# A change to a kernel

A Trainium2 kernel in Tile. Each change is traced through the code before it is run; then its result is given, and at the end why.

## The inputs

From the reference program:

~~~python
D_MODEL = 1024
BATCH = 1
SEQ = 256
DEPTH = 2
N_MIXERS = 2
SB_HEADS = 16
SB_HEAD_DIM = D_MODEL // SB_HEADS
Q_BLOCK = 128
D_RNN = (D_MODEL * 5) // 4
LRU_BLOCKS = 10
LRU_BLOCK_W = D_RNN // LRU_BLOCKS
CONV_W = 4
LRU_C = 8.0
D_FF = ((8 * D_MODEL // 3 + 127) // 128) * 128
N_SUB = 3
MACARON_W = 0.5
EPS = 1e-6
N_SB_LAYERS = (DEPTH + 1) // 2
N_LRU_LAYERS = DEPTH // 2
kernel_name = "hybrid_stickbreak_rglru_macaron_adaln"
_drawn_inputs = setup_inputs
def setup_inputs(seed: int = 0) -> dict:
    key = jax.random.key(seed)
    ks = jax.random.split(key, 24)
    D = D_MODEL
    f32 = jnp.float32
    nrm = lambda k, shape, s: jax.random.normal(k, shape, f32) * s
    x = nrm(ks[0], (BATCH, SEQ, D), 1.0)
    c = nrm(ks[1], (BATCH, D), 1.0)
    mod_w = nrm(ks[2], (DEPTH, D, N_SUB * 3 * D), 0.2 * D ** -0.5)
    mod_b = nrm(ks[3], (DEPTH, N_SUB * 3 * D), 0.05)
    norm_g = 1.0 + nrm(ks[4], (DEPTH, N_SUB, D), 0.02)
    ffn_w_gu = nrm(ks[5], (DEPTH, 2, D, 2 * D_FF), D ** -0.5)
    ffn_w_down = nrm(ks[6], (DEPTH, 2, D_FF, D), D_FF ** -0.5)
    sb_w_qkv = nrm(ks[7], (N_SB_LAYERS, D, 3 * D), D ** -0.5)
    sb_w_o = nrm(ks[8], (N_SB_LAYERS, D, D), D ** -0.5)
    lru_w_in = nrm(ks[9], (N_LRU_LAYERS, D, 2 * D_RNN), D ** -0.5)
    lru_conv_w = nrm(ks[10], (N_LRU_LAYERS, CONV_W, D_RNN), CONV_W ** -0.5)
    lru_conv_b = nrm(ks[11], (N_LRU_LAYERS, D_RNN), 0.02)
    lru_w_r = nrm(ks[12], (N_LRU_LAYERS, LRU_BLOCKS, LRU_BLOCK_W, LRU_BLOCK_W), LRU_BLOCK_W ** -0.5)
    lru_b_r = nrm(ks[13], (N_LRU_LAYERS, D_RNN), 0.1)
    lru_w_i = nrm(ks[14], (N_LRU_LAYERS, LRU_BLOCKS, LRU_BLOCK_W, LRU_BLOCK_W), LRU_BLOCK_W ** -0.5)
    lru_b_i = nrm(ks[15], (N_LRU_LAYERS, D_RNN), 0.1)
    a_c = jax.random.uniform(ks[16], (N_LRU_LAYERS, D_RNN), f32, 0.9, 0.999)
    a0 = a_c ** (1.0 / LRU_C)
    lru_lambda = jnp.log(a0) - jnp.log1p(-a0)
    lru_w_out = nrm(ks[17], (N_LRU_LAYERS, D_RNN, D), D_RNN ** -0.5)
    final_norm_g = 1.0 + nrm(ks[18], (D,), 0.02)
    return {"x": x, "c": c, "mod_w": mod_w, "mod_b": mod_b, "norm_g": norm_g,
            "ffn_w_gu": ffn_w_gu, "ffn_w_down": ffn_w_down,
            "sb_w_qkv": sb_w_qkv, "sb_w_o": sb_w_o,
            "lru_w_in": lru_w_in, "lru_conv_w": lru_conv_w, "lru_conv_b": lru_conv_b,
            "lru_w_r": lru_w_r, "lru_b_r": lru_b_r, "lru_w_i": lru_w_i, "lru_b_i": lru_b_i,
            "lru_lambda": lru_lambda, "lru_w_out": lru_w_out, "final_norm_g": final_norm_g}
def setup_inputs(seed=0):
    import zlib
    import numpy as np
    out = dict(_drawn_inputs(seed))
    spreads = {}
    factors = {'lru_b_r': 8.0, 'lru_b_i': 3.405, 'final_norm_g': 2.909}
    for name, (base, spread) in spreads.items():
        noise = np.random.default_rng([zlib.crc32(name.encode()), seed]).standard_normal(out[name].shape)
        drawn = base * np.exp(spread * noise) if base else spread * noise
        out[name] = __import__('jax').numpy.asarray(drawn.astype(out[name].dtype))
    for name, factor in factors.items():
        out[name] = (out[name] * factor).astype(out[name].dtype)
    return out
~~~

## The kernel

This version passes the check below. Parts that the changes do not touch are left out, as marked.

~~~python
from contextlib import ExitStack
import concourse.bass as bass
import concourse.tile as tile
from concourse import mybir
from concourse._compat import with_exitstack
F32 = mybir.dt.float32
F32R = mybir.dt.float32r
BF16 = mybir.dt.bfloat16
AF = mybir.ActivationFunctionType
ALU = mybir.AluOpType
PSUM = bass.MemoryType.PSUM
P = 128
T = 256
TX = T + 2
D = 1024
KD = D // P
DFF = 2816
NF = DFF // P
DR = 1280
NR = DR // P
NB = NR // 2
S = 384
EPS = 1e-6
NEG = -1e30
LRU_C = 8.0
MAC = 0.5
CH = 2048
HALF = 1024
SQ = 8
NFIRST = 2
LAT0, RATE0, RATE = 950.0, 390.0, 360.0
SMALL = (1, 7)
NA = 2
HXPAD, HKPAD, ARPAD = 112, 16, 176
KICKS = (2, 3, 7, 9, 11, 15, 19)
OFF_NG = 0
OFF_MB = OFF_NG + 6 * KD
OFF_FG = OFF_MB + 2 * 9 * KD
OFF_CW = OFF_FG + KD
OFF_CB = OFF_CW + 4 * NR
OFF_BR = OFF_CB + NR
OFF_BI = OFF_BR + NR
OFF_LAM = OFF_BI + NR
NPAR = OFF_LAM + NR
NP0 = OFF_MB + 3 * KD
TABLES = {
    "silu": "silu_and_others",
    "sqrt": "sqrt_and_others",
    "lnexp": "natural_log_exp_and_others",
    "sig": "sigmoid_and_others",
    "exp": "exp_and_others",
    "gelu": "gelu_apprx_tanh_and_others",
}
TABLE_NS = 1283.0
CELL = P
LOOK, MARGIN = 6, 500.0
class Space:
    def __init__(self, name, cells, view, prev=()):
        self.name, self.cells, self.view, self.prev = name, cells, view, prev
        self.queue, self.head, self.live = [], 0, 0
        self.exclusive = False
        self.last = 0.0
        self.free = [0.0] * cells
    def fit(self, n):
        best = None
        for a in range(self.cells - n + 1):
            part = self.free[a : a + n]
            if None in part:
                continue
            t = max(part)
            if best is None or t < best[0]:
                best = (t, a)
        return best
    def drained(self):
        return self.head == len(self.queue) and self.live == 0
class Buf:
    def __init__(self, space=None, n=1, ap=None, name=""):
        self.space, self.n, self.fixed, self.name = space, n, ap, name
        self.at, self.uses, self.hist, self.all, self.users = None, 0, {}, [], []
    def __call__(self):
        return self.fixed if self.fixed is not None else self.space.view(self.at, self.n)
class Op:
    __slots__ = ("eng", "cost", "fn", "deps", "succ", "left", "ready", "allocs", "bufs", "table", "prio", "nominal",
                 "start", "end", "seq", "soft", "lat")
LAT = {"PE": 230.0, "ACT": 210.0, "DVE": 170.0, "DMA": 3500.0, "POOL": 200.0}
START = {"PE": 1170.0, "DVE": 2840.0, "ACT": 1960.0, "DMA": 1750.0}
SAME = {"PE": 0.0, "ACT": 140.0, "DVE": 60.0, "DMA": 0.0, "POOL": 100.0}
class Program:
    def __init__(self):
        self.ops, self.loads = [], {}
        self.pe = 0.0
    def op(self, eng, cost, fn, r=(), w=(), after=(), table=None, lat=None):
        o = Op()
        o.eng, o.cost, o.fn, o.table, o.lat = eng, cost, fn, table, lat
        o.deps, o.succ, o.allocs, o.seq = {}, [], [], len(self.ops)
        o.nominal = self.pe if eng == "PE" else None
        if eng == "PE":
            self.pe += cost
            self.last_pe = o
        bufs = set()
        for acc, write in ((r, False), (w, True)):
            for b in acc:
                b, part = b if isinstance(b, tuple) else (b, None)
                bufs.add(b)
                if write and b.space is not None and not b.hist:
                    o.allocs.append(b)
                    b.space.queue.append(b)
                parts = list(b.hist) if part is None else [part, None]
                for q in parts:
                    h = b.hist.get(q)
                    if h is None:
                        continue
                    if h[0] is not None:
                        o.deps[h[0]] = True
                    if write:
                        for x in h[1]:
                            o.deps.setdefault(x, False)
                if write:
                    if part is None:
                        b.hist = {None: [o, []]}
                    else:
                        b.hist[part] = [o, []]
                else:
                    b.hist.setdefault(part, [None, []])[1].append(o)
        for x in after:
            o.deps.setdefault(x, False)
        o.deps.pop(o, None)
        for b in bufs:
            b.uses += 1
            b.users.append(o)
            if b.space is not None and b.space.exclusive:
                for x in b.all:
                    if x.eng != eng:
                        o.deps[x] = True
                b.all.append(o)
        o.bufs = bufs
        self.ops.append(o)
        return o
    @staticmethod
    def lag(a, b, data):
        if a.eng == b.eng:
            return SAME[a.eng] if data else 0.0
        return (a.lat or LAT[a.eng]) if data else 100.0
    def schedule(self):
        ops = self.ops
        for o in ops:
            for d, data in o.deps.items():
                d.succ.append((o, data))
        spaces = {b.space for o in ops for b in o.bufs if b.space is not None}
        for o in ops:
            o.soft = []
        for sp in spaces:
            alloc = {b: o for o in ops for b in o.allocs if b.space is sp}
            j, used = 0, 0
            for i, b in enumerate(sp.queue):
                if i:
                    alloc[sp.queue[i - 1]].soft.append((alloc[b], False))
                while j < len(sp.queue) and used + sp.queue[j].n <= sp.cells:
                    used += sp.queue[j].n
                    j += 1
                if j < len(sp.queue):
                    a = alloc[sp.queue[j]]
                    for u in b.users:
                        if u.seq < a.seq:
                            u.soft.append((a, True))
                used -= b.n
        for o in reversed(ops):
            p = o.nominal if o.nominal is not None else self.pe + 1e5
            for s, data in o.succ:
                p = min(p, s.prio - o.cost - self.lag(o, s, data))
            for s, held in o.soft:
                p = min(p, s.prio - (o.cost + 100.0 if held else 0.0))
            o.prio = p
        for o in ops:
            o.left, o.ready = len(o.deps), 0.0
        free = {e: START.get(e, 0.0) for e in LAT}
        cand = {e: [] for e in LAT}
        for o in ops:
            if not o.left:
                cand[o.eng].append(o)
        table = None
        order = []
        busy, gap, loads = 0.0, None, self.loads
        late = 0.0
        queue = {e: sorted((o for o in ops if o.eng == e), key=lambda o: (o.prio, o.seq)) for e in ("ACT", "DVE")}
        head = {e: 0 for e in queue}
        for o in ops:
            o.start = None
        def guess(o, depth):
            t = 0.0
            for d, data in o.deps.items():
                if d.start is not None:
                    t = max(t, d.end + self.lag(d, o, data))
                elif depth == 0:
                    return None
                else:
                    g = guess(d, depth - 1)
                    if g is None:
                        return None
                    t = max(t, max(g, free[d.eng]) + d.cost + self.lag(d, o, data))
            return t
        def wait_for(e, t, o):
            q = queue[e]
            while head[e] < len(q) and q[head[e]].start is not None:
                head[e] += 1
            n, i = 0, head[e]
            slack = o.prio + late - t
            while n < LOOK and i < len(q):
                u = q[i]
                i += 1
                if u.start is not None:
                    continue
                n += 1
                if u is o or u.prio >= o.prio:
                    break
                g = guess(u, 3)
                if g is None or g >= t + o.cost or g <= t:
                    continue
                if u.prio + late - g < o.cost and u.prio + late - g < slack - MARGIN:
                    return g
            return None
        def possible(o):
            t = o.ready
            for b in o.allocs:
                sp = b.space
                if sp.queue[sp.head] is not b:
                    return None
                for q in sp.prev:
                    if not q.drained():
                        return None
                    t = max(t, q.last)
                f = sp.fit(b.n)
                if f is None:
                    return None
                t = max(t, f[0])
            return t
        while len(order) < len(ops):
            best, again = None, False
            for e, c in cand.items():
                ok = []
                for o in c:
                    t = possible(o)
                    if t is not None:
                        ok.append((max(t, free[e]), o))
                if not ok:
                    continue
                t0 = min(t for t, _ in ok) + 60.0
                pick = None
                for t, o in ok:
                    if t > t0:
                        continue
                    p = o.prio
                    if o.table is not None and o.table != table:
                        p += 4000.0
                    if pick is None or (p, o.seq) < pick[:2]:
                        pick = (p, o.seq, t, o)
                if e in queue:
                    g = wait_for(e, pick[2], pick[3])
                    if g is not None:
                        fits = [(o.prio, o.seq, t, o) for t, o in ok
                                if t + o.cost <= g + 100.0 and (o.table is None or o.table == table)]
                        if fits:
                            pick = min(fits, key=lambda v: v[:2])
                        else:
                            free[e] = min(g, pick[2] + 150.0)
                            again = True
                            continue
                if best is None or (pick[2], pick[0]) < best[:2]:
                    best = (pick[2], pick[0], pick[3])
            if best is None and again:
                continue
            if best is None:
                raise RuntimeError("no operation can go on")
            t, _, o = best
            cand[o.eng].remove(o)
            if o.eng == "ACT":
                if t - busy >= TABLE_NS and (gap is None or t - busy > gap[0]):
                    gap = (t - busy, o)
# ... lines 279 to 285 left out
                busy = t + o.cost
            o.start, o.end = t, t + o.cost
            free[o.eng] = o.end
            if o.eng == "PE":
                late = t - o.nominal
            for b in o.allocs:
                sp = b.space
                sp.head += 1
                sp.live += 1
                b.at = sp.fit(b.n)[1]
                for i in range(b.at, b.at + b.n):
                    sp.free[i] = None
            for b in o.bufs:
                b.uses -= 1
                if b.uses == 0 and b.space is not None:
                    sp = b.space
                    sp.live -= 1
                    t = o.end + 120.0 if b.hist else o.end
                    b.rel = max(getattr(b, "rel", 0.0), t)
                    for i in range(b.at, b.at + b.n):
                        sp.free[i] = b.rel
                    sp.last = max(sp.last, b.rel)
                else:
                    b.rel = max(getattr(b, "rel", 0.0), o.end + 120.0)
            for s, data in o.succ:
                s.left -= 1
                s.ready = max(s.ready, o.end + self.lag(o, s, data))
                if not s.left:
                    cand[s.eng].append(s)
            order.append(o)
        return sorted(order, key=lambda o: o.start)
def c_act(n, psum=False, ptr=0):
    return (51.0 if psum else 93.0) + 0.8333 * n + 93.0 * ptr
def c_dve(n):
    return 68.0 + 1.042 * n
def c_mm(n, passes=3):
    return (432.0 if passes == 4 else 114.0 * passes) * max(n, 256) / 256
def c_dma(n, rate=RATE):
    return n * P * 4 / rate + 20.0
@with_exitstack
def trunk(ctx, tc, xT, cb, par, modw, gu0, gu, wdn, qk, wv, wo, win, wri, wout, out):
    nc = tc.nc
    act, dve, pe, pool, sp = nc.scalar, nc.vector, nc.tensor, nc.gpsimd, nc.sync
    ctx.enter_context(tc.manual_schedule())
    pr = Program()
    const = ctx.enter_context(tc.tile_pool(name="const", bufs=1))
    psum = ctx.enter_context(tc.tile_pool(name="ps", bufs=1, space=PSUM))
    def f32(ap):
        return ap.bitcast(F32)
    def ring(name, n, cols, dt=F32, pl=const, pitch=0):
        if pitch:
            whole = pl.tile([P, n * pitch], dt, tag=name, name=name)
            tiles = [whole[:, i * pitch : i * pitch + cols] for i in range(n)]
        else:
            tiles = [pl.tile([P, cols], dt, tag=f"{name}{i}", name=f"{name}{i}") for i in range(n)]
        return Space(name, n, lambda at, _: tiles[at]), tiles
# ... lines 342 to 347 left out
    const.tile([P, HXPAD], F32, tag="pad0", name="pad0")
    hxr, _ = ring("hx", 20, TX, F32R, pitch=320)
    const.tile([P, HKPAD], F32, tag="pad2", name="pad2")
# ... lines 351 to 367 left out
        def view(which):
            def v(at, n):
                enter(k)
                return phase["tiles"][which][:, at * CELL : (at + n) * CELL]
            return v
# ... lines 373 to 376 left out
    def enter(k):
        if phase["now"] == k:
            return
        assert phase["now"] == k - 1
        if phase["stack"] is not None:
            phase["stack"].close()
        st = ExitStack()
        pl = st.enter_context(tc.tile_pool(name=f"ph{k}", bufs=1, reuse_waits="tile"))
        tiles = []
        for n, c, dt in zip("rf", phases[k]["size"], (F32R, F32)):
            tiles.append(pl.tile([P, c * CELL], dt, name=f"arena{n}{k}") if c else None)
        phase.update(tiles=tiles, stack=st, now=k)
    def fixed(name, cols, dt=F32):
        return const.tile([P, cols], dt, tag=name, name=name)
# ... lines 391 to 423 left out
    def col(off, n=1):
        return pars()[:, off : off + n]
# ... lines 426 to 430 left out
    fixed("pad1", ARPAD)
    def dma(dst, src, n, w, after=(), lat=None, rate=RATE):
        return pr.op("DMA", c_dma(n, rate), lambda: sp.dma_start(dst(), src), w=w, after=after, lat=lat)
    def act_dma(dst, src, r, w, lat=2600.0):
        return pr.op("ACT", 60.0, lambda: act.dma_start(dst(), src), r, w, lat=lat)
    def A(o, i, f, n, r, w, table=None, psum=False, ptr=0, after=(), **kw):
        def fn():
            act.activation(o(), i(), f, **{k: (v() if callable(v) else v) for k, v in kw.items()})
        return pr.op("ACT", c_act(n, psum, ptr), fn, r, w, after, table)
    def V(fn, n, r, w, cost=None, ptr=0):
        return pr.op("DVE", cost or c_dve(n) + 62.0 * ptr, fn, r, w)
    def load(src, n, name, chain=None, size=HALF):
        raw = Buf(rawr, name=f"raw_{name}")
# ... lines 444 to 447 left out
        for a in range(0, n, size):
# ... lines 449 to 453 left out
            def fh(h=h, a=a, m=m):
                act.activation(h()[:, :m], raw()[:, a : a + m], AF.Copy)
            def fl(h=h, lo=lo, a=a, m=m):
                dve.tensor_tensor(lo()[:, :m], raw()[:, a : a + m], f32(h()[:, :m]), ALU.subtract)
            pr.op("ACT", c_act(m), fh, [(raw, part)], [h])
            V(fl, m, [(raw, part), h], [lo])
            res.append((h, lo))
        return res
    class Acc:
        def __init__(self, name):
            self.b = Buf(banks, name=name)
            self.started = False
        def group(self, part, o, w, wc, xs, xc, stop, parts=(None,), passes=(0, 1, 2)):
# ... lines 467 to 470 left out
            xh, xl = xs
            def fn():
                seq = ((wh, xh), (wh, xl), (wl, xh))
                for n, i in enumerate(passes):
                    u, v = seq[i]
                    pe.matmul(o(b()), wc(u()), xc(v()), start=start and n == 0, stop=stop and n == len(passes) - 1,
                              skip_group_check=True)
# ... lines 478 to 481 left out
            wr = [(b, part)] + ([(b, "start")] if start else [])
            return pr.op("PE", c_mm(n, len(passes)), fn, rd, wr)
    xs_n = [T]
    def group32(acc, part, o, w, wc, x32, xc, n, stop):
        b = acc.b
        start = not acc.started
        acc.started = True
        wb = w[0] if isinstance(w, tuple) else w
        pr.op("PE", c_mm(n, 4), lambda: pe.matmul(o(b()), wc(wb()), xc(x32()), start=start, stop=stop, skip_group_check=True),
              [w, x32] + ([] if start else [(b, "start")]), [(b, part)] + ([(b, "start")] if start else []))
    def group(acc, part, o, w, wc, xs, xc, n, stop, parts=(None,)):
        xs_n[0] = n
        return acc.group(part, o, w, wc, xs, xc, stop, parts)
    def mod_tile(l, s, w, t, after=(), lat=None, rate=RATE, raw=None):
        m = mraw[l, s, w]
        raw = raw or Buf(modr)
        load_ = dma(raw, modw[l, (s * 3 + w) * KD + t], D, [raw], after, lat, rate)
        def fn():
            dve.scalar_tensor_tensor(raw(), raw(), 1.0, cact(), ALU.mult, ALU.mult, accum_out=m()[:, t : t + 1])
        V(fn, D, [raw, cact], [raw, (m, t)])
        return load_
    def mod_final(l, s, w, t0=0, n=KD):
# ... lines 504 to 521 left out
    def add_square(gen, d):
        if d == 0:
            q = ssq[gen] = Buf(ssqr)
            A(q, x[d], AF.Square, T, [x[d]], [q])
            return
        q = Buf(sqr)
        A(q, x[d], AF.Square, T, [x[d]], [q])
        a = ssq[gen]
        if gen == "end" and d >= KD - 2:
            ssq[gen] = (a if isinstance(a, tuple) else (a,)) + (q,)
        else:
            V(lambda: dve.tensor_tensor(a(), a(), q(), ALU.add), T, [q, a], [a])
    def rstd(gen):
        qs = ssq.pop(gen)
        qs = qs if isinstance(qs, tuple) else (qs,)
        b = Buf(banks)
        for i, q in enumerate(qs):
            pr.op("PE", c_mm(T, 4), lambda i=i, q=q: pe.matmul(b()[:, :T], ones, q(), start=i == 0, stop=i == len(qs) - 1),
                  [q] + [b] * (i > 0), [b])
        r = Buf(rmsr)
        o = Buf(rstr)
        A(r, lambda: b()[:, :T], AF.Ln, T, [b], [r], table="lnexp", psum=True, ptr=1, bias=eps_t, scale=1.0 / D)
        A(o, r, AF.Exp, T, [r], [o], table="lnexp", scale=-0.5)
        return o
    def scaled(gen, d):
        gs, sh = mfin[gen + (1,)], mfin[gen + (0,)]
        hi, lo = Buf(hxr), Buf(hxr)
        gcur.setdefault(gen, []).append((hi, lo))
        c = slice(d, d + 1)
        shc = lambda: sh()[:, c].to_broadcast([P, 2])
        A(lambda: hi()[:, T:], shc, AF.Copy, 2, [(sh, d)], [(hi, 1)])
        V(lambda: dve.tensor_tensor(lo()[:, T:], shc(), f32(hi()[:, T:]), ALU.subtract), 2, [(sh, d), (hi, 1)], [(lo, 1)])
        A(lambda: hi()[:, :T], x[d], AF.Copy, T, [x[d], (gs, d)], [(hi, 0)], ptr=1, scale=lambda: gs()[:, c])
        V(lambda: dve.scalar_tensor_tensor(lo()[:, :T], x[d](), gs()[:, c], f32(hi()[:, :T]), ALU.mult, ALU.subtract), T,
          [x[d], (gs, d), (hi, 0)], [(lo, 0)], ptr=1)
    def norm_chunk(gen, d, q, plain=None):
        gs, sh = mfin[gen + (1,)], mfin[gen + (0,)]
        hp, hi, lo = Buf(hpr), Buf(hxr), Buf(hxr)
        hcur.setdefault(gen, []).append((hi, lo))
        c = slice(d, d + 1)
        V(lambda: dve.scalar_tensor_tensor(hp(), x[d](), gs()[:, c], q(), ALU.mult, ALU.mult), T, [x[d], (gs, d), q], [hp], ptr=1)
        if plain is not None:
            A(plain, hp, AF.Identity, T, [hp, (sh, d)], [plain], ptr=1, bias=lambda: sh()[:, c])
        A(lambda: hi()[:, :T], hp, AF.Identity, T, [hp, (sh, d)], [hi], ptr=1, bias=lambda: sh()[:, c])
        V(lambda: dve.scalar_tensor_tensor(lo()[:, :T], hp(), sh()[:, c], f32(hi()[:, :T]), ALU.add, ALU.subtract), T,
          [hp, (sh, d), hi], [lo], ptr=1)
    def norm(gen, q):
        for d in range(KD):
            norm_chunk(gen, d, q)
        other_copy(gen)
    def other_copy(gen, k=0):
        hi, lo = hcur[gen][k]
        h2, l2 = hkick[gen] = Buf(hkr), Buf(hkr)
        A(h2, lambda: f32(hi()[:, :T]), AF.Copy, T, [hi], [h2])
        V(lambda: dve.tensor_copy(l2(), f32(lo()[:, :T])), T, [lo], [l2])
# ... lines 577 to 582 left out
        def step(d, k):
            acc, j = place[d]
            y, yc = ys(k)
            o = lambda b: b[:, j * T : (j + 1) * T]
            if k < 2 * n32:
                c0 = (k % 2) * D + d * P
                group32(acc, j, o, ws[k], lambda u: u[:, c0 : c0 + P], y, lambda v: v[:, yc], T, False)
            else:
                group(acc, j, o, ws[k], lambda u: u[:, d * P : (d + 1) * P], y, lambda v: v[:, yc], T, k == 2 * n - 1)
        def residual(d):
            finish(gate, nxt, d, *place[d])
# ... lines 594 to 616 left out
    def finish(gate, nxt, d, acc, j):
        def fn():
            dve.scalar_tensor_tensor(x[d](), acc.b()[:, j * T : (j + 1) * T], gate()[:, d : d + 1], x[d](), ALU.mult,
                                     ALU.add)
        V(fn, T, [(acc.b, j), (gate, d), x[d]], [x[d]], ptr=1)
        add_square(nxt, d)
        if nxt != "end":
            scaled(nxt, d)
        else:
            A(x[d], x[d], AF.Copy, T, [x[d], pars], [x[d]], ptr=1, scale=lambda: col(OFF_FG + d))
# ... lines 627 to 640 left out
    def up(acc, ws, gen, kick=False, k0=0):
        first = NA if gen == (0, 0) else 0
        ks = [first] + [k for k in range(k0, KD) if k != first]
        for n, k in enumerate(ks):
            for g in range(2):
                i, c0 = (k - k0) // 4, (k - k0) % 4 * 256 + g * P
                h = hkick[gen] if kick and n == 0 else hcur[gen][k]
                group(acc, (g, 0), lambda b, g=g: b[:, g * T : (g + 1) * T], ws[i],
                      lambda u, c0=c0: u[:, c0 : c0 + P], h, lambda v: v[:, :T], T, n == len(ks) - 1)
    def kick_op(acc, j):
        b = acc.b
        pr.op("PE", 130.0, lambda: pe.matmul(b()[:, j * T : j * T + 64], zero, ident[:, :64], start=False, stop=False,
                                             skip_group_check=True), [(b, "start")], [(b, j)])
    def up_first(gen, ws, scale=(1.0, 1.0)):
# ... lines 655 to 665 left out
        def evict(i, g):
            b, t, c = accs[i][g].b, Buf(tr), Buf(bcr)
            V(lambda: dve.tensor_scalar(c()[:, :1], b()[:, T : T + 1], scale[g], None, ALU.mult), 1, [b], [c])
            V(lambda: dve.scalar_tensor_tensor(t(), b()[:, :T], scale[g], q(), ALU.mult, ALU.mult), T, [b, q], [t])
            return t, c, lambda: c()[:, :1]
# ... lines 671 to 673 left out
    def swiglu_tile(acc, y, old=None):
        b = acc.b
        sg, a = Buf(sgr), Buf(ar)
        if old is None:
            A(sg, lambda: b()[:, :T], AF.Silu, T, [(b, (0, 0))], [sg], table="silu", psum=True)
            V(lambda: dve.tensor_tensor(a(), b()[:, T:], sg(), ALU.mult), T, [(b, (1, 0)), sg], [a])
        else:
            p = old
            V(lambda: dve.tensor_tensor(p(), b(), p(), ALU.add), 2 * T, [(b, (0, 0)), (b, (1, 0)), old], [old])
            A(sg, lambda: p()[:, :T], AF.Silu, T, [old], [sg], table="silu")
            V(lambda: dve.tensor_tensor(a(), p()[:, T:], sg(), ALU.mult), T, [old, sg], [a])
        split(y, a, T)
    def split(y, a, n):
        A(y[0], a, AF.Copy, n, [a], [y[0]])
        V(lambda: dve.tensor_tensor(y[1](), a(), f32(y[0]()), ALU.subtract), n, [a, y[0]], [y[1]])
    def ffn(l, s, nxt, hook):
        j = 2 * l + (s == 2)
        R, F = new_phase(2 * NF * 2, 4 * SQ if j == 0 else 0)
        ys = []
        def tile_out():
            ys.append((Buf(R, 2), Buf(R, 2)))
            return ys[-1]
        if j == 0:
# ... lines 697 to 703 left out
            def early(k, w):
                if k == KD:
                    return
                last[:] = [mod_tile(0, 0, w, k, last, LAT0, RATE0, Buf(F, 8) if k < 2 else None)]
                m, f = mraw[0, 0, w], mfin[0, 0, w]
                mc, fc = lambda: m()[:, k : k + 1], lambda: f()[:, k : k + 1]
                if w == 0:
                    A(fc, mc, AF.Identity, 1, [(m, k), (pars, 0)], [(f, k)], ptr=1, bias=lambda: col(OFF_MB + k))
                else:
                    A(fc, mc, AF.Identity, 1, [(m, k), (pars, 0), base], [(f, k)], ptr=2, bias=lambda: base()[:, k : k + 1],
                      scale=lambda: col(OFF_NG + k))
# ... lines 715 to 731 left out
            def tiles(accs, k, ws, size, stop):
                for f in range(SQ):
                    for g in range(2):
                        i, c0 = divmod((f * 2 + g) * P, size)
                        group(accs[f], (g, 0), lambda b, g=g: b[:, g * T : (g + 1) * T], ws[i],
                              lambda u, c0=c0: u[:, c0 : c0 + P], hcur[0, 0][k], lambda v: v[:, :T], T, stop)
            def weights(src, k, rows):
                size = HALF // 2 if k in SMALL else HALF
                done = [0]
                def chain(dst, s, n, w):
                    chained(dst, s, n, w)
                    done[0] += n
                    if rows and done[0] % HALF == 0:
                        early(k + 1, 2 - done[0] // HALF)
                return load(src, CH, f"gu0_{k}", chain, size), size
# ... lines 747 to 775 left out
            def first_out(g, gr, gc, u, ur, uc):
                sg, a = Buf(sgr), Buf(ar)
                A(sg, g, AF.Silu, T, [g, gr], [sg], table="silu", ptr=1, bias=gc)
                V(lambda: dve.scalar_tensor_tensor(a(), u(), uc(), sg(), ALU.add, ALU.mult), T, [u, ur, sg], [a], ptr=1)
                split(tile_out(), a, T)
# ... lines 781 to 792 left out
    def attention(l, s, nxt, hook):
        R, F = new_phase(88, 24)
        A(lam, lambda: col(OFF_LAM, NR), AF.Abs, NR, [pars], [lam], after=[pr.last_pe])
        A(lam, lam, AF.Exp, NR, [lam], [lam], table="lnexp", scale=-1.0)
        A(lam, lam, AF.Ln, NR, [lam], [lam], table="lnexp", bias=1.0)
# ... lines 798 to 802 left out
        def v_load(fp):
            vs[fp] = (Acc(f"v{fp}"), load(wv[fp], CH, f"v{fp}"))
        def v_mm(fp, tb):
            acc, w = vs[fp]
            for k in range(KD):
# ... lines 808 to 812 left out
                acc.started = True
                def fn(start=start, k=k, hh=hh, hl=hl, wh=wh, wl=wl, c0=c0, b=b):
                    o = b()[:, tb * T : (tb + 1) * T]
                    for n, (u, v) in enumerate(((hh, wh), (hh, wl), (hl, wh))):
                        pe.matmul(o, u()[:, tb * P : (tb + 1) * P], v()[:, c0 : c0 + 256], start=start and n == 0,
                                  stop=k == KD - 1 and n == 2, skip_group_check=True)
                pr.op("PE", c_mm(T), fn, [wh, wl, hh, hl] + ([] if start else [(b, "start")]),
                      [(b, tb)] + ([(b, "start")] if start else []))
        def v_out(fp):
            acc, _ = vs[fp]
            b = acc.b
            y = Buf(R, 4, name=f"vh{fp}"), Buf(R, 4, name=f"vl{fp}")
            rd = [(b, 0), (b, 1)]
            A(y[0], b, AF.Copy, 512, rd, [y[0]], psum=True)
            V(lambda: dve.tensor_tensor(y[1](), b(), f32(y[0]()), ALU.subtract), 512, rd + [y[0]], [y[1]])
            vs[fp] = y
        def q_load(f):
            return load(qk[f], CH, f"qk{f}")
# ... lines 831 to 835 left out
                def put(g, t, rd, c):
                    cols = slice(g * T, (g + 1) * T)
                    A(lambda: y[0]()[:, cols], t, AF.Identity, T, [t, rd], [(y[0], g)], ptr=1, bias=c)
                    V(lambda: dve.scalar_tensor_tensor(y[1]()[:, cols], t(), c(), f32(y[0]()[:, cols]), ALU.add,
                                                       ALU.subtract), T, [t, rd, (y[0], g)], [(y[1], g)])
# ... lines 841 to 845 left out
            def put2(g, scale):
                b, rd = acc.b, (acc.b, (g, 0))
                cols = slice(g * T, (g + 1) * T)
                A(lambda: y[0]()[:, cols], lambda: b()[:, cols], AF.Copy, T, [rd], [(y[0], g)], psum=True, scale=scale)
                V(lambda: dve.scalar_tensor_tensor(y[1]()[:, cols], b()[:, cols], scale, f32(y[0]()[:, cols]), ALU.mult,
                                                   ALU.subtract), T, [rd, (y[0], g)], [(y[1], g)])
# ... lines 852 to 854 left out
        BL = (slice(0, T), slice(T, S))
        def blk(ap, i):
            return ap.rearrange("p (e s) -> p e s", e=2)[:, :, BL[i]]
        def hd(ap, e):
            return ap[:, e * S : (e + 1) * S]
        def scores(f):
# ... lines 861 to 863 left out
            def masked(e):
                b = zs[f][e]
                def fn():
                    diag = b().rearrange("p (e t) -> p e t", e=2)[:, :, :P]
                    pe.matmul(diag, ident, mask.rearrange("p (e t) -> p e t", e=2), start=True, stop=False,
                              skip_group_check=True)
                pr.op("PE", c_mm(T, 1), fn, [], [b])
            zb = zs[f]
            def products():
                for i, (kc, qc) in enumerate(((slice(T, T + P), slice(0, T)), (slice(T + P, 2 * T), slice(P, T)))):
                    for n, (v, w) in enumerate(((qh, qh), (qh, ql), (ql, qh))):
                        for e in range(2):
                            rows = slice(e * 64, (e + 1) * 64)
                            pe.matmul(zb[e]()[:, BL[i]], v()[rows, kc], w()[rows, qc], start=False,
                                      stop=i == 1 and n == 2, skip_group_check=True)
            for e in range(2):
                masked(e)
            pr.op("PE", 730.0, products, [qh, ql], list(zb))
            for e in range(2):
                A(lambda e=e: hd(u(), e), lambda b=zs[f][e]: b()[:, :S], AF.Abs, S, [zs[f][e]], [(u, e)], psum=True)
# ... lines 884 to 890 left out
        def sums(f):
            sp_ = ws_.pop(f)
            w = Buf(F, 6, name=f"w{f}")
            def head(e):
                b = zs[f][e]
                def fn():
                    for q in sp_:
                        pe.matmul(b()[:, :S], ntri, hd(q(), e), start=False, stop=False, skip_group_check=True)
                    for j, q in enumerate(sp_):
                        pe.matmul(b()[:, P:T], none_, hd(q(), e)[:, T:], start=False, stop=j == 1, skip_group_check=True)
                pr.op("PE", c_mm(S, 2) + c_mm(P, 2), fn, list(sp_), [b])
                A(lambda: hd(w(), e), lambda: b()[:, :S], AF.Exp, S, [b], [(w, e)], table="lnexp", psum=True)
            for e in range(2):
                head(e)
            zs.pop(f)
            y = os_[f] = Buf(R, 6, name=f"wh{f}"), Buf(R, 6, name=f"wl{f}")
            split(y, w, W2)
        def values(f):
            wh, wl = os_.pop(f)
            vh, vl = vs[f // 2]
            b = Buf(banks)
            def fn():
                for tb in range(2):
                    vc = slice(tb * T + (f % 2) * P, tb * T + (f % 2 + 1) * P)
                    o = b() if tb == 0 else b().rearrange("p (e t) -> p e t", e=2)[:, :, P:]
                    for i, (u, v) in enumerate(((vh, wh), (vh, wl), (vl, wh))):
                        pe.matmul(o, u()[:, vc], blk(v(), tb), start=tb == 0 and i == 0, stop=i == 2,
                                  skip_group_check=True)
            pr.op("PE", c_mm(512) + c_mm(T), fn, [vh, vl, wh, wl], [b])
            oh, ol = os_[f] = Buf(R, 2, name=f"oh{f}"), Buf(R, 2, name=f"ol{f}")
            for e in range(2):
                rows = slice(e * 64, (e + 1) * 64)
                bi = lambda e=e, rows=rows: b()[rows, e * T : (e + 1) * T]
                A(lambda rows=rows: oh()[rows, :], bi, AF.Copy, T, [b], [(oh, e)], psum=True)
                V(lambda rows=rows, bi=bi: dve.tensor_tensor(ol()[rows, :], bi(), f32(oh()[rows, :]), ALU.subtract), T,
                  [b, (oh, e)], [(ol, e)])
        def v_proj(fp):
            v_load(fp)
            for tb in range(2):
                v_mm(fp, tb)
            v_out(fp)
        for f in range(8):
            hook(f)
            q_proj(f)
            if f >= 2:
                values(f - 2)
            if f in (0, 1, 3, 5):
                v_proj((f + 1) // 2)
            if f >= 1:
                sums(f - 1)
            scores(f)
        def tail(c):
            if c == 0:
                values(6)
                sums(7)
            if c == 1:
                values(7)
        down(l, s, nxt, [wo[:, 2 * c : 2 * c + 2, :].rearrange("p k d -> p (k d)") for c in range(4)],
             lambda k: (os_[k], slice(0, T)), 2, lambda c: hook(8 + c), tail, kicks=(1,))
    def rglru(l, s, nxt):
        N32 = 1
        R, F = new_phase(8 * (NB - N32), 86)
        xc, rr, th, gt, sig, wg, firsts = {}, {}, {}, {}, [], {}, []
        def of(t, n):
            return t[n // 2], n % 2, slice((n % 2) * T, (n % 2 + 1) * T)
        def conv(n, evict):
            xb = Buf(xbr)
            evict(n % 2, xb)
            if n % 2 == 0:
                xc[n // 2] = Buf(F, 4)
            c, e, cs = of(xc, n)
            V(lambda: dve.tensor_scalar(c()[:, cs], xb()[:, 1 : 1 + T], col(OFF_CW + n), col(OFF_CB + n), ALU.mult,
                                        ALU.add), T, [xb, pars], [(c, e)], ptr=2)
            for tap in range(1, 4):
                V(lambda tap=tap: dve.scalar_tensor_tensor(c()[:, cs], xb()[:, 1 + tap : 1 + tap + T],
                                                           col(OFF_CW + tap * NR + n), c()[:, cs], ALU.mult, ALU.add), T,
                  [xb, pars, (c, e)], [(c, e)], ptr=1)
        def gates(n):
            acc = Acc(f"ri{n}")
            if n % 4 == 0:
                m = min(4, NR - n)
                w = wg[n // 4] = Buf(modr)
                dma(lambda: w()[:, : m * 256], wri[:, n : n + m].rearrange("p n c -> p (n c)"), m * 256, [w])
            w = wg[n // 4]
            c, e, cs = of(xc, n)
            if e == 0:
                rr[n // 2], th[n // 2] = Buf(F, 4), Buf(F, 4)
            r, t = rr[n // 2], th[n // 2]
            for g in range(2):
                c0 = (n % 4) * 256 + g * P
                b, start = acc.b, g == 0
                pr.op("PE", c_mm(T, 4), lambda g=g, c0=c0, start=start: pe.matmul(
                    b()[:, g * T : (g + 1) * T], w()[:, c0 : c0 + P], c()[:, cs], start=start, stop=True,
                    skip_group_check=True), [w, (c, e)] + ([] if start else [(b, "start")]),
                    [(b, g)] + ([(b, "start")] if start else []))
            i = Buf(sgr)
            sig.append(A(lambda: r()[:, cs], lambda: b()[:, :T], AF.Sigmoid, T, [(b, 0), pars], [(r, e)], table="sig",
                         psum=True, ptr=1, bias=lambda: col(OFF_BR + n)))
            sig.append(A(i, lambda: b()[:, T:], AF.Sigmoid, T, [(b, 1), pars], [i], table="sig", psum=True, ptr=1,
                         bias=lambda: col(OFF_BI + n)))
            sig.append(A(lambda: t()[:, cs], lambda: r()[:, cs], AF.Tanh, T, [(r, e), psp], [(t, e)], table="sig", ptr=1,
                         scale=lambda: psp()[:, n : n + 1]))
            V(lambda: dve.tensor_tensor(c()[:, cs], c()[:, cs], i(), ALU.mult), T, [(c, e), i], [(c, e)])
        def xb_proj(n2):
            if n2 == 0:
                firsts.append(up_first((l, s), [load(win[1, i], CH, f"xb{i}") for i in range(NFIRST)]))
            if n2 < NFIRST:
                ts = next(firsts[0])
                def evict(e, xb):
                    t, rd, c = ts[e]
                    A(lambda: xb()[:, 4:], t, AF.Identity, T, [t, rd], [xb], ptr=1, bias=c)
            else:
                acc = Acc(f"xb{n2}")
                up(acc, load(win[1, n2], CH, f"xb{n2}"), (l, s), True)
                def evict(e, xb):
                    A(lambda: xb()[:, 4:], lambda: acc.b()[:, e * T : (e + 1) * T], AF.Copy, T, [(acc.b, (e, 0))], [xb],
                      psum=True)
            for e in range(2):
                conv(2 * n2 + e, evict)
        def gate_proj(n2):
            acc = Acc(f"gt{n2}")
            up(acc, load(win[0, n2], CH, f"gt{n2}"), (l, s), True)
            b = acc.b
            g = gt[n2] = Buf(F, 4)
            A(g, b, AF.Copy, 2 * T, [(b, (0, 0)), (b, (1, 0))], [g], psum=True)
        for n2 in range(NB):
            xb_proj(n2)
            if n2 >= 2:
                gates(2 * n2 - 4)
                gates(2 * n2 - 3)
        gate_proj(0)
        for n in range(6, NR):
            gates(n)
        exps, sqs, ys = [], [], []
        def decay(n2):
            r, t, q = rr[n2], th[n2], Buf(F, 4)
            for e in range(2):
                n, cs = 2 * n2 + e, slice(e * T, (e + 1) * T)
                exps.append(A(lambda cs=cs: r()[:, cs], lambda cs=cs: r()[:, cs], AF.Exp, T, [(r, e), nsp], [(r, e)],
                              table="exp", ptr=1, scale=lambda n=n: nsp()[:, n : n + 1], after=sig))
            A(q, r, AF.Square, 2 * T, [(r, 0), (r, 1)], [q])
            tt = [(t, 0), (t, 1)]
            V(lambda: dve.scalar_tensor_tensor(t(), q(), 1.0, t(), ALU.add, ALU.mult), 2 * T, [q] + tt, tt)
        def scan(n2):
            r, t, c = rr[n2], th[n2], xc[n2]
            tt, cc = [(t, 0), (t, 1)], [(c, 0), (c, 1)]
            sqs.append(A(t, t, AF.Sqrt, 2 * T, tt, tt, table="sqrt", after=exps))
            V(lambda: dve.tensor_tensor(c(), c(), t(), ALU.mult), 2 * T, cc + tt, cc)
            for e in range(2):
                cs = slice(e * T, (e + 1) * T)
                V(lambda cs=cs: dve.tensor_tensor_scan(t()[:, cs], r()[:, cs], c()[:, cs], 0.0, ALU.mult, ALU.add), T,
                  [(c, e), (r, e)], [(t, e)])
        def output(n2):
            g, t = gt[n2], th[n2]
            A(g, g, AF.Gelu_apprx_tanh, 2 * T, [g], [g], table="gelu", after=sqs)
            tt = [(t, 0), (t, 1)]
            V(lambda: dve.tensor_tensor(t(), t(), g(), ALU.mult), 2 * T, tt + [g], tt)
            if n2 < N32:
                y = t
            else:
                y = Buf(R, 4), Buf(R, 4)
                A(y[0], t, AF.Copy, 2 * T, tt, [y[0]])
                V(lambda: dve.tensor_tensor(y[1](), t(), f32(y[0]()), ALU.subtract), 2 * T, tt + [y[0]], [y[1]])
            for e in range(2):
                ys.append((y, slice(e * T, (e + 1) * T)))
        for n2 in range(NB):
            decay(n2)
        for n2 in range(NB):
            scan(n2)
        for n2 in range(1, NB):
            gate_proj(n2)
        for n2 in range(NB):
            output(n2)
        down(l, s, nxt, [wout[:, 2 * c : 2 * c + 2, :].rearrange("p k d -> p (k d)") for c in range(NB)],
             lambda k: ys[k], 2, n32=N32, kicks=(N32,))
    def final():
        q = rstd("end")
        def put(d0, n, eng, queue):
            o = xall[:, d0 * T : (d0 + n) * T].rearrange("p (d t) -> p d t", d=n)
            xs = x[d0 : d0 + n]
            def scale():
                (dve if eng == "DVE" else pool).tensor_tensor(o, o, q().unsqueeze(1).to_broadcast([P, n, T]), ALU.mult)
            pr.op(eng, c_dve(n * T) if eng == "DVE" else 150.0 + 2.2 * n * T, scale, xs + [q], xs)
            if queue == "SP":
                pr.op("DMA", c_dma(n * T), lambda: sp.dma_start(out[:, d0 : d0 + n, :], o), xs, [])
            else:
                act_dma(lambda: out[:, d0 : d0 + n, :], o, xs, [])
        for d0, n, eng, queue in ((0, 1, "DVE", "SP"), (2, 2, "POOL", "ACT"), (1, 1, "DVE", "ACT"), (4, 1, "DVE", "SP"),
                                  (5, 1, "DVE", "ACT"), (6, 1, "DVE", "SP"), (7, 1, "DVE", "ACT")):
            put(d0, n, eng, queue)
    last = []
    def chained(dst, src, n, w):
        last[:] = [dma(dst, src, n, w, last, LAT0, RATE0)]
    def busy(n):
        b = Buf(banks)
        for _ in range(n):
            pr.op("PE", 430.0, lambda: [pe.matmul(b()[:, :T], zero, mask, start=True, stop=True) for _ in range(2)], [], [b], [pr.last_pe])
    def first_loads():
        c, b = Buf(modr), [Buf(banks), Buf(banks)]
        act_dma(lambda: pars()[:, :NP0], par[:, :NP0], [], [(pars, 0)])
        last[:] = [pr.op("DMA", 450.0, lambda: sp.dma_start(c()[:1, :], cb), [], [c], last, lat=LAT0 - 440.0)]
        for h in range(2):
            cs = slice(h * 512, (h + 1) * 512)
            pr.op("PE", 4 * 427.0, lambda h=h, cs=cs: pe.matmul(b[h]()[:, :], ones[:1, :], c()[:1, cs], start=True, stop=True),
                  [c], [b[h]])
            A(lambda cs=cs: cact()[:, cs], b[h], AF.Silu, 512, [b[h]], [(cact, h)], table="silu", psum=True)
        def square(d, q, eng):
            if eng == "ACT":
                A(q, x[d], AF.Square, T, [x[d]], [q])
            else:
                V(lambda: dve.tensor_tensor(q(), x[d](), x[d](), ALU.mult), T, [x[d]], [q])
        def add(a, b):
            V(lambda: dve.tensor_tensor(a(), a(), b(), ALU.add), T, [a, b], [a])
        total = []
        for d in range(0, KD, 4):
            o = xall[:, d * T : (d + 4) * T].rearrange("p (d t) -> p d t", d=4)
            chained(lambda o=o: o, xT[:, d : d + 4, :], 4 * T, x[d : d + 4])
            t, q, u, v = Buf(ssqr), Buf(hpr), Buf(sqr), Buf(sqr)
            for i, (z, eng) in enumerate(((t, "DVE"), (q, "ACT"), (u, "ACT"), (v, "DVE" if d else "ACT"))):
                square(d + i, z, eng)
                if i:
                    add(t, z)
            total.append(t)
        ssq[0, 0] = tuple(total)
    first_loads()
    parts = [(0, 0, 2), (0, 1, 1), (0, 1, 0), (0, 1, 2), (0, 2, 1), (0, 2, 0), (0, 2, 2)]
    parts += [(1, i, w) for i in range(3) for w in (1, 0, 2)]
    steps = [parts[:3], parts[3:4], parts[4:5], parts[5:6], parts[6:9], parts[9:12]] + [[p] for p in parts[12:]]
    todo = [(key, t) for step in steps for t0 in (range(0, KD, 4) if len(step) > 1 else (0,)) for key in step
            for t in range(t0, t0 + (4 if len(step) > 1 else KD))]
    rate = {0: (1.0, SQ, 42), 1: (1.5, 0, 9), 2: (1.3, 0, 32), 3: (1.3, 0, 32)}
    due = {0: 24, 1: 48, 2: 72, 3: len(todo)}
    def hook(ph):
        r, lo, hi = rate[ph]
        done = [0.0]
        def fn(pos):
            if pos < lo:
                return
            done[0] += r * (pos - done[1] if len(done) > 1 else 1)
            done[1:] = [pos]
            while todo and (done[0] >= 1.0 or (pos >= hi and len(parts) * KD - len(todo) < due[ph])):
                done[0] -= 1.0
                key, t = todo.pop(0)
                mod_tile(*key, t, after=[pr.last_pe])
                if t % 4 == 3:
                    mod_final(*key, t - 3, 4)
        return fn
    ffn(0, 0, (0, 1), hook(0))
    attention(0, 1, (0, 2), hook(1))
    ffn(0, 2, (1, 0), hook(2))
    ffn(1, 0, (1, 1), hook(3))
    rglru(1, 1, (1, 2))
    assert not todo
    ffn(1, 2, "end", lambda f: None)
    final()
    order = pr.schedule()
    import sys
    [print("PLAN", o.eng, round(o.start), round(o.end), o.seq, file=sys.stderr) for o in order]
    for o in order:
        for t in pr.loads.get(o, []):
            act.preload_act_table_set(TABLES[t])
        o.fn()
    phase["stack"].close()
def _layout(i):
    import numpy as np
    def cols(v):
        return np.asarray(v).reshape(-1, P).T
    c = np.ascontiguousarray
    a = {}
    a["xT"] = c(i["x"].reshape(T, KD, P).transpose(2, 1, 0))
    a["cb"] = c(i["c"].reshape(1, D))
    a["par"] = c(np.concatenate(
        [cols(i[n]) for n in ("norm_g", "mod_b", "final_norm_g", "lru_conv_w", "lru_conv_b", "lru_b_r", "lru_b_i",
                              "lru_lambda")], axis=1))
    a["modw"] = c(i["mod_w"].transpose(0, 2, 1)).reshape(2, 9 * KD, P, D)
    gu = i["ffn_w_gu"].reshape(4, KD, P, 2, NF, P)
    first = gu[0].transpose(0, 1, 3, 2, 4)
    a["gu0"] = np.concatenate([first[:, :, :SQ], first[:NA, :, SQ : 2 * SQ]]).reshape(KD + NA, P, SQ * 2 * P)
    a["gu"] = c(gu.transpose(0, 4, 2, 1, 3, 5)).reshape(4, NF, P, CH)
    a["wdn"] = c(i["ffn_w_down"].reshape(4, NF, P, KD, P).transpose(0, 2, 3, 1, 4)).reshape(4, P, NF * D)
    w = i["sb_w_qkv"].reshape(KD, P, 3, 8, P)
    a["qk"] = c(w[:, :, :2].transpose(3, 1, 0, 2, 4)).reshape(8, P, CH)
    a["wv"] = c(w[:, :, 2].reshape(KD, P, 4, 2 * P).transpose(2, 1, 0, 3)).reshape(4, P, CH)
    a["wo"] = c(i["sb_w_o"].reshape(KD, P, D).transpose(1, 0, 2))
    w = i["lru_w_in"].reshape(KD, P, 2, NR // 2, 2 * P)
    a["win"] = c(w.transpose(2, 3, 1, 0, 4)).reshape(2, NR // 2, P, CH)
    w = np.stack([i["lru_w_r"].reshape(NR, P, P), i["lru_w_i"].reshape(NR, P, P)], axis=1)
    a["wri"] = c(w.transpose(2, 0, 1, 3)).reshape(P, NR, 2 * P)
    a["wout"] = c(i["lru_w_out"].reshape(NR, P, D).transpose(1, 0, 2))
    return a
_INS = ["xT", "cb", "par", "modw", "gu0", "gu", "wdn", "qk", "wv", "wo", "win", "wri", "wout"]
def kernel(**inputs):
    import numpy as np
    import concourse.bacc as bacc
    from concourse.bass_utils import run_bass_kernel_spmd
    laid = _layout({k: np.asarray(v) for k, v in inputs.items()})
    nc = bacc.Bacc("TRN2", target_bir_lowering=False, num_devices=1, dynamic_dma_scratch_size=2048)
    arrays, args = {}, []
    for name in _INS:
        a = laid[name]
        arrays[f"in_{name}"] = a
        args.append(nc.dram_tensor(f"in_{name}", a.shape, mybir.dt.from_np(a.dtype), kind="ExternalInput").ap())
    args.append(nc.dram_tensor("out_0", (P, KD, T), F32, kind="ExternalOutput").ap())
    with tile.TileContext(nc) as tc:
        trunk(tc, *args)
    r = run_bass_kernel_spmd(nc, [arrays], core_ids=[0])
    o = r.results[0]["out_0"]
    return np.ascontiguousarray(o.transpose(2, 1, 0)).reshape(1, T, D)
~~~

## The check

Each version is built for the chip and then run in the instruction-level simulator with its race detector on. The run must end, and the outputs must be finite and agree with the reference within bounds. A version can fail by a data race, a semaphore race, a deadlock, NaN or inf, wrong values, a read of memory that it has not written, or a refusal by the build. The simulator fills memory that was never written with NaN and refuses most reads of bytes that still belong to an earlier tile. Tile gives a tile its slot at its first write; tiles of one tag take their slots in the order in which the code first writes them, while other ready work may be reordered; a deadlock over slots is found when the kernel is built.

## Change 1, to the kernel above

~~~diff
--- before.py
+++ after.py
@@ -28,7 +28,7 @@
 HALF = 1024
 SQ = 8
 NFIRST = 2
-LAT0, RATE0, RATE = 950.0, 390.0, 360.0
+LAT0, RATE0, RATE = 2000.0, 390.0, 360.0
 SMALL = (1, 7)
 NA = 2
 HXPAD, HKPAD, ARPAD = 112, 16, 176
@@ -1088,7 +1088,7 @@
     def first_loads():
         c, b = Buf(modr), [Buf(banks), Buf(banks)]
         act_dma(lambda: pars()[:, :NP0], par[:, :NP0], [], [(pars, 0)])
-        last[:] = [pr.op("DMA", 450.0, lambda: sp.dma_start(c()[:1, :], cb), [], [c], last, lat=LAT0 - 440.0)]
+        last[:] = [pr.op("DMA", 450.0, lambda: sp.dma_start(c()[:1, :], cb), [], [c], last, lat=510.0)]
         for h in range(2):
             cs = slice(h * 512, (h + 1) * 512)
             pr.op("PE", 4 * 427.0, lambda h=h, cs=cs: pe.matmul(b[h]()[:, :], ones[:1, :], c()[:1, cs], start=True, stop=True),
@@ -1145,7 +1145,7 @@
     final()
     order = pr.schedule()
     import sys
-    [print("PLAN", o.eng, round(o.start), round(o.end), o.seq, file=sys.stderr) for o in order]
+    [print("PLAN", o.eng, round(o.start), round(o.end), o.seq, o.fn.__code__.co_firstlineno,  file=sys.stderr) for o in order]
     for o in order:
         for t in pr.loads.get(o, []):
             act.preload_act_table_set(TABLES[t])
~~~

### Trace

1. The hunks in order.
   - Hunk 1: `LAT0` goes from 950.0 to 2000.0. It is a number of the planner's cost model and names no buffer, bank, semaphore, tag or shape.
   - Hunk 2: the `cb` load's `lat=LAT0 - 440.0` becomes `lat=510.0`. The destination `c()[:1, :]`, the source and the dependencies keep their text.
   - Hunk 3: the PLAN print gains `o.fn.__code__.co_firstlineno`, read on the host at build time.

2. Hunk 2 first. The old value was 950.0 - 440.0 = 510.0, and the new literal is 510.0. This op's planned latency is unchanged, so the hunk cancels the effect of hunk 1 on this one load.

3. Where `LAT0` still acts. The printed use is `mod_tile(0, 0, w, k, last, LAT0, RATE0, ...)` in `early`, which passes it to `dma(..., lat=lat)`. `chained` passes `LAT0, RATE0` too, for the xT loads and the gu0 weights. Each ends in `pr.op("DMA", ..., lat=lat)`, where `o.lat` is stored. The only printed reader is `lag`: `return (a.lat or LAT[a.eng]) if data else 100.0`. So a consumer on another engine is planned 1050 ns later after such a load.

4. Does the chain of loads slow too? `last` goes in as `after`, recorded by `o.deps.setdefault(x, False)`. Both ends are DMA, so `lag` gives `SAME` or 0.0 with data False. The loads start as before unless a slot is late. Consumers of xT, gu0 halves and early modw rows are planned later; `prio` of those loads falls by up to 1050. The emitted order of instructions may therefore differ.

5. Can a different order lose a dependency? Ops enter `cand` only when `s.left` reaches 0, that is, after every predecessor was placed. The result is `sorted(order, key=lambda o: o.start)`. For a sorted order to keep a producer ahead of its consumer, the consumer's start must exceed or equal the producer's. `s.ready = max(s.ready, o.end + self.lag(o, s, data))` with lag at least 0 and positive cost gives that. A larger lag only widens it, and the sort is stable.

6. Are slots safe under a new order? `possible` demands `sp.queue[sp.head] is b`, so buffers of a space are taken in code order, and `fit` refuses cells holding None. Freed cells carry `b.rel`, at least the last user's end, and `t = max(t, f[0])` puts the new writer after it. Therefore the old users precede the new writer in the emitted list. Real waiting comes from Tile's tracking of accesses over the tiles, which works from the emitted order; planned times impose nothing on the hardware.

7. Could the planner stall, with "no operation can go on"? Spaces are allocated in program order; an op holding a later buffer cannot take its slot before an earlier one. The arena spaces can fragment, since `fit` picks the earliest free position and timings move. In phase 0 `F` is `4 * SQ` = 32 cells, with `Buf(F, 8)` for k < 2 plus other uses in lines left out. Fragmentation there cannot be summed from the print. In the rglru phase, F has 86 cells with 4-cell buffers, so positions can be unaligned if mixed sizes occur; the printed ones are all 4. In attention F has 24 cells, with `Buf(F, 6)` in `sums` and sizes in `scores` left out. The changed latency reaches only phase 0 loads, but it shifts later decisions slightly. Nothing printed shows a block, and a later release generally frees and merges cells.

8. Phase entry: `assert phase["now"] == k - 1` runs on emission. `possible` takes `q.drained()` over `sp.prev` and `q.last` as a lower bound on time, so the next arena's first user sorts after the earlier arena's users. That holds for any latency.

9. Activation tables: `table` is tracked during scheduling and `pr.loads` records preloads per op; that code is partly left out. ACT ops run one after another in planned time since `free[o.eng] = o.end`, so the sorted ACT order is the scheduling order. A new order gets its own loads; no list is fixed in advance.

10. PSUM banks under reorder: the started flags are set in code order, and `(b, "start")` as read and write forces the `start=True` matmul before the others of its bank. The Trainium skill says such a flag clears the whole bank's bits over the written quadrants; the dependency keeps it first. Where the space is `exclusive`, accesses by other engines are ordered by `b.all`.

11. Hunk 3: does every `o.fn` have `__code__`? Printed calls to `pr.op` pass lambdas or `def` functions: `fn`, `fh`, `fl`, `scale`, `products`. `V(fn, ...)` receives lambdas, `fn` or `fl`. A `functools.partial` would raise, and none is printed. The closing site is `pr.op("PE", 730.0, products, ...)` and its like. The f-less print writes to stderr only.

12. Weighing. The change moves planned starts of operations and adds a field to the PLAN print. The riskiest effect is a new emission order, closed by `if not s.left` with non-negative lag, and by slot checks in `possible`. The residue is a planner dead end or an order-dependent flaw in unseen lines. The forecast is that the version passes.

Verdict before the run: it passes the check (chance of passing: 90 in 100).

### Result

The version passed the check.

## Why change 1 passed

A near version read memory that it had not written, or went out of bounds:

~~~text
RuntimeError: Attempt to read data for sbuf tensor rawm0_74 (id: 9) accessed memory that's uninitialized
~~~

From that version to this one:

~~~diff
--- before.py
+++ after.py
@@ -29,5 +29,5 @@
 SQ = 8
 NFIRST = 2
-LAT0, RATE0, RATE = 950.0, 390.0, 360.0
+LAT0, RATE0, RATE = 2000.0, 390.0, 360.0
 SMALL = (1, 7)
 NA = 2
@@ -84,5 +84,5 @@
                  "start", "end", "seq", "soft", "lat")
 LAT = {"PE": 230.0, "ACT": 210.0, "DVE": 170.0, "DMA": 3500.0, "POOL": 200.0}
-START = {"PE": 1170.0, "DVE": 2840.0, "ACT": 1960.0, "DMA": 2800.0}
+START = {"PE": 1170.0, "DVE": 2840.0, "ACT": 1960.0, "DMA": 1750.0}
 SAME = {"PE": 0.0, "ACT": 140.0, "DVE": 60.0, "DMA": 0.0, "POOL": 100.0}
 class Program:
@@ -1089,5 +1089,5 @@
         c, b = Buf(modr), [Buf(banks), Buf(banks)]
         act_dma(lambda: pars()[:, :NP0], par[:, :NP0], [], [(pars, 0)])
-        last[:] = [pr.op("DMA", 450.0, lambda: sp.dma_start(c()[:1, :], cb), [], [c], last, lat=LAT0 - 1490.0)]
+        last[:] = [pr.op("DMA", 450.0, lambda: sp.dma_start(c()[:1, :], cb), [], [c], last, lat=510.0)]
         for h in range(2):
             cs = slice(h * 512, (h + 1) * 512)
~~~

The planner's latencies decide the emitted order. `schedule` ends in `sorted(order, key=lambda o: o.start)`, and a consumer's earliest start comes from `s.ready = max(s.ready, o.end + self.lag(o, s, data))`. The planner guarantees that order only if cost plus lag is not negative. For the `cb` load the cost is 450.0 and the lag is now 510.0, so the first matmul is planned at least 960 after the load starts and is emitted after it. Raising `LAT0` to 2000.0 only lengthens positive lags elsewhere. The third line that differs, the DMA entry of `START` (2800.0 against 1750.0), moves when the loads are planned and cannot by itself put a consumer ahead of its load.

The near version had `LAT0 = 950.0` with `lat=LAT0 - 1490.0`, that is -540.0. As `a.lat or LAT[a.eng]` takes any nonzero value, the matmul became ready at start + 450 - 540 = start - 90. With PE free it sorts ahead of its own load and reads `c()[:1, cs]` unwritten. The message names `rawm0_74`; that this is `c`'s `modr` slot is likely, since the ring's definition is left out. `deps` orders only the planner's picks; the emitted list follows start times.

The deciding rule comes from the code, with the message showing the symptom. In the kernel before the change, `LAT0 - 440.0` gave the same 510.0. No chip run of either version is shown.

The trace in hindsight. Step 5 decided it: a consumer cannot sort ahead of its producer while lag is at least 0 and cost is positive. Step 2 supplies the key number, 950.0 - 440.0 = 510.0. Recounted against the code: the 1050 shift, `4 * SQ` = 32, and the 24 and 86 cells of F.

The pass settles for this build the open doubts of step 7 (a planner dead end) and step 11 (`__code__` on every `fn`). Steps 7, 9 and 10 leaned partly on lines left out. The trace did not say that a negative `lat` is accepted unchecked, which is how the near version broke.

To carry over. When an edit retunes a constant in a planner that sorts instructions by planned start, recompute every expression derived from it and check that cost plus latency stays non-negative for each producer; otherwise a reader can be emitted before its load.
